# A change to a kernel

A Trainium2 kernel in Tile. Each change is traced through the code before it is run; then its result is given, and at the end why.

## The inputs

From the reference program:

~~~python
D_MODEL = 1024
BATCH = 1
SEQ = 512
DEPTH = 1
N_META = 16
EPS = 1e-6
D_HY = 512
HY_GROUPS = 8
HY_SHORT = 3
HY_EMB = 33
HY_BANDS = (HY_EMB - 1) // 2
HY_FFN = 64
HY_TARGET = 1e-2
HY_DECAY_HI = 0.3
HY_DECAY_LO = 1.5
D_RG = 1024
RG_HEADS = 8
RG_HEAD_DIM = D_RG // RG_HEADS
RG_CONV = 4
RG_C = 8.0
PEER_HEADS = 8
N_KEYS = 128
N_EXPERTS = N_KEYS * N_KEYS
D_KEY = 256
D_HALF = D_KEY // 2
PEER_TOPK = 16
PEER_CHUNK = 16
D_IN = 3 * D_HY + 2 * D_RG + 2 * D_MODEL
kernel_name = 'hybrid_hyena_rglru_peer_encoder'
~~~

The reference program's inputs, by name, type and shape:

~~~text
x: float32 [1, 512, 1024]
meta: float32 [16, 1024]
g_final: float32 [1024]
g_mix: float32 [1, 1024]
w_in: float32 [1, 1024, 5632]
b_gate: float32 [1, 2048]
hy_conv_w: float32 [1, 3, 1536]
hy_conv_b: float32 [1, 1536]
hy_w1: float32 [1, 33, 64]
hy_b1: float32 [1, 64]
hy_w2: float32 [1, 64, 64]
hy_b2: float32 [1, 64]
hy_w3: float32 [1, 64, 1024]
hy_b3: float32 [1, 1024]
hy_freq: float32 [1, 2, 64]
hy_skip: float32 [1, 512]
hy_out: float32 [1, 512, 1024]
rg_conv_w: float32 [1, 2, 4, 1024]
rg_conv_b: float32 [1, 2, 1024]
rg_gate_w: float32 [1, 2, 2, 8, 128, 128]
rg_gate_b: float32 [1, 2, 2, 1024]
rg_lambda: float32 [1, 2, 1024]
rg_out: float32 [1, 1024, 1024]
w_out: float32 [1, 1024, 1024]
g_ffn: float32 [1, 1024]
peer_wq: float32 [1, 1024, 2048]
peer_keys: float32 [1, 8, 2, 128, 128]
peer_u: float32 [1, 16384, 1024]
peer_v: float32 [1, 16384, 1024]
~~~

## The kernel

This version passes the check below. Parts that the changes do not touch are left out, as marked.

~~~python
import math
from contextlib import ExitStack
import numpy as np
import concourse.bass as bass
import concourse.tile as tile
from concourse import mybir
F32 = mybir.dt.float32
F16 = mybir.dt.float16
U32 = mybir.dt.uint32
AF = mybir.ActivationFunctionType
OP = mybir.AluOpType
AX = mybir.AxisListType
PSUM = bass.MemoryType.PSUM
DRAM = bass.MemoryType.DRAM
D = 1024
SEQ = 512
META = 16
L = SEQ + META
# ... lines 19 to 22 left out
NK = 128
TOPK = 16
MAGIC = 12582912.0
FN = 5
FC = 106
# ... lines 28 to 37 stand in the diff
S_C = 64.0
S_E = 16.0
S_Y = 4.0
S_YH = 16.0
S_HO = 1024.0
S_XC = 32.0
S_RGW = 512.0
S_YR = 16.0
S_M = 32.0
S_KEY = 512.0
S_G = 4096.0
S_P = 64.0
S_V = 128.0
VEC = {}
_o = 0
for _n, _c in (('g_mix', 8), ('g_ffn', 8), ('g_final', 8), ('b_gate', 16), ('hy_conv_w', 36), ('hy_conv_b', 12),
# ... lines 54 to 57 left out
class Kernel:
    def __init__(self, ctx, tc, a, out, dbg=None):
        self.ctx, self.tc, self.nc, self.a, self.out = ctx, tc, tc.nc, a, out
        self.dbg = dbg
        self.keep = ctx.enter_context(tc.tile_pool(name="keep", bufs=1))
        self.wp = ctx.enter_context(tc.tile_pool(name="wp", bufs=1))
# ... lines 64 to 69 left out
    def dump(self, name, ap):
        if self.dbg is not None and name in self.dbg:
            self.nc.sync.dma_start(self.dbg[name], ap)
    def split(self, hi, lo, src, s):
        self.nc.scalar.activation(hi, src, AF.Copy, scale=s)
        self.nc.vector.scalar_tensor_tensor(lo, src, s, hi, op0=OP.mult, op1=OP.subtract)
    def mm3(self, ps, lh, ll, rh, rl, first, last):
        mm = self.nc.tensor.matmul
        mm(ps, lh, rh, start=first, stop=False)
# ... lines 79 to 85 stand in the diff
            src, s, n, dst = self.jobs[self.nl]
            t = self.wp.tile([128, D], F32, name="wf", bufs=self.WF)
            self.nc.sync.dma_start(t[:, :n], src)
            self.loaded[self.nl] = t
            self.nl += 1
    def w_prep(self, upto):
        while self.nr <= min(upto, len(self.jobs) - 1):
            i = self.nr
            self.w_load(i)
            src, s, n, dst = self.jobs[i]
            t = self.loaded.pop(i)
            if dst is None:
                h = self.wp.tile([128, 2, D], F16, name="wh", bufs=self.WH)
# ... lines 99 to 101 left out
                hi, lo = dst()
                self.ready[i] = None
            self.split(hi, lo, t[:, :n], s)
            self.nr += 1
            self.w_load(i + self.WF)
# ... lines 107 to 117 stand in the diff
        nc.vector.scalar_tensor_tensor(t, ms, -0.5, y, op0=OP.mult, op1=OP.mult)
        nc.vector.tensor_tensor(t, t, y, OP.mult)
        nc.vector.scalar_tensor_tensor(y, t, 1.5, y, op0=OP.add, op1=OP.mult)
    def norm_apply(self, pool, tag, x, g, rs, dst, n):
        nc = self.nc
        prev = None
        for c in range(9):
            if c < 8:
                nt = pool.tile([128, n], F32, name="nt_" + g, tag=tag, bufs=2)
                nc.vector.scalar_tensor_tensor(nt, x(c), self.vec(g, c), rs, op0=OP.mult, op1=OP.mult)
                nc.scalar.activation(dst[:, 0, c, :], nt, AF.Copy, scale=S_N)
            if prev is not None:
                nc.vector.scalar_tensor_tensor(dst[:, 1, c - 1, :], prev, S_N, dst[:, 0, c - 1, :],
                                               op0=OP.mult, op1=OP.subtract)
            prev = nt
    def vec(self, name, i=0, n=1):
        o, c = VEC[name]
        return self.vt[:, o + i:o + i + n]
    def sin_args(self, pool, ps, bias, freq):
# ... lines 137 to 143 left out
        c2 = float(np.float32(np.round((2 * math.pi - c1) * 2 ** 21) / 2 ** 21))
        c3 = float(np.float32(2 * math.pi - c1 - c2))
# ... lines 146 to 155 left out
        ps = psum.tile([128, 2, 512], F32, name="ps_f", tag="pg")
# ... lines 157 to 162 left out
    def filter_taps(self, p, psum, w3, h2, pq, dec):
# ... lines 164 to 190 left out
        for j in range(FN):
            ps = mms(j)
            if prev is not None:
# ... lines 194 to 198 left out
    def filter_dft(self, p, psum, hy, pq, kri):
        nc, a = self.nc, self.a
        kcs = []
        def load(f):
            if f < FN:
                kc = p.tile([FC, 2, 2, FN, FC], F16, name="kc", bufs=3)
# ... lines 205 to 222 left out
    def flush_evac(self):
        if self.evac is not None:
            f, self.evac = self.evac, None
            f()
    def proj(self, psum, full, evac, bg=()):
# ... lines 228 to 230 left out
        ps = psum.tile([128, 2, 512], F32, name="ps_p", tag="pp")
        n = self.n
        for c in range(8):
            lh, ll = w[:, 0, c * 128:(c + 1) * 128], w[:, 1, c * 128:(c + 1) * 128]
            if full:
                for x, y in ((lh, 0), (lh, 1), (ll, 0)):
                    for h in range(2):
                        nc.tensor.matmul(ps[:, h, :HL], x, n[:, y, c, h * HL:(h + 1) * HL],
                                         start=(c == 0 and x is lh and y == 0), stop=(c == 7 and x is ll))
# ... lines 240 to 245 left out
    def front(self, xt, acc):
        nc, tc, a, keep = self.nc, self.tc, self.a, self.keep
        ctx = ExitStack()
        psum = ctx.enter_context(tc.tile_pool(name="psf", bufs=2, space=PSUM))
        fr = ctx.enter_context(tc.tile_pool(name="fr", bufs=1))
        jobs = self.jobs
        w_in = a["w_in"]
        def add(src, s, n=D, dst=None):
            jobs.append((src, s, n, dst))
# ... lines 255 to 268 left out
        for i in range(4):
            def d(i=i):
                v = p3["rgw"].rearrange("p s u j -> p s (u j)")
                return v[:, 0, i * D:(i + 1) * D], v[:, 1, i * D:(i + 1) * D]
            add(a["rg_gate_w"][:, i * D:(i + 1) * D], S_RGW, D, d)
# ... lines 274 to 282 left out
        for i in range(4):
            jobs.append((a["wq"][i], S_W, D, None))
        for i in range(2):
            jobs.append((a["keys"][:, i * D:(i + 1) * D], S_KEY, D,
                         lambda i=i: (self.ksv[:, 0, i * D:(i + 1) * D], self.ksv[:, 1, i * D:(i + 1) * D])))
        for i in range(4, 16):
            jobs.append((a["wq"][i], S_W, D, None))
        self.u0 = len(jobs)
        for i in range(128):
            jobs.append((a["peer_u"][i], S_W, D, None))
        self.v0 = len(jobs)
        for i in range(128):
            jobs.append((a["peer_v"][i], S_V, D, None))
# ... lines 296 to 298 left out
        n = fr.tile([128, 2, 8, L], F16, name="n", tag="n")
        self.n = n
        y_hy = fr.tile([128, 2, 4, SEQ], F16, name="y_hy")
        p2 = ctx.enter_context(ExitStack())
        hy = p2.enter_context(tc.tile_pool(name="hy", bufs=1))
        kri = []
        pf = ctx.enter_context(ExitStack())
        fp = pf.enter_context(tc.tile_pool(name="filt", bufs=1, side="right"))
        hs = fp.tile([FFN + 1, L + 2 * FFN + 4], F32, name="hs")
        nc.sync.dma_start(hs, a["hy_small"][:, :L + 2 * FFN + 4])
        for c in range(0, 8, 2):
            nc.sync.dma_start(xt[:, c:c + 2, :], a["ht"][:, c:c + 2, :])
        nc.sync.dma_start(self.vt, a["vecs"])
# ... lines 312 to 318 stand in the diff
            setattr(self, name, t)
        h1 = fp.tile([FFN, L], F32, name="h1")
        h2 = fp.tile([FFN + 1, L], F32, name="h2")
        pq = fp.tile([FC, 2, 2, FN, D_HY], F16, name="pq")
        dec = fp.tile([FC, FN, D_HY], F32, name="dec")
# ... lines 324 to 330 left out
        with tc.tile_pool(name="nrm", bufs=1, side="right") as np_:
            pn = psum.tile([128, 2, 512], F32, name="ps_n", tag="pp")
            sq = None
            for c in range(8):
# ... lines 335 to 342 left out
                for h in range(2):
                    nc.tensor.matmul(pn[:, h, :HL], self.ones, t[:, h * HL:(h + 1) * HL], start=c == 0, stop=c == 7)
            self.w_prep(0)
            rs = np_.tile([128, L], F32, name="rs")
            self.rsqrt_mean(np_, pn, L, rs)
            next(mlp[0], None)
            next(mlp[1])
            self.norm_apply(np_, "nt", lambda c: xt[:, c, :], 'g_mix', rs, n, L)
# ... lines 351 to 354 left out
        def conv3(ps, blk, dst, lo):
# ... lines 356 to 358 left out
            nc.scalar.activation(pad[:, 1:L + 1].rearrange("p (h w) -> p h w", h=2), ps[:, :, :HL], AF.Copy,
                                 scale=1.0 / (S_N * S_W))
            m = L - lo
            nc.scalar.activation(dst, pad[:, 1 + lo:1 + lo + m], AF.Identity, scale=self.vec('hy_conv_w', 12 + blk),
                                 bias=self.vec('hy_conv_b', blk))
            for j in (0, 2):
                nc.vector.scalar_tensor_tensor(dst, pad[:, j + lo:j + lo + m], self.vec('hy_conv_w', 12 * j + blk), dst,
# ... lines 366 to 383 left out
        for _ in bg:
            pass
        for _ in dft:
            pass
        pf.close()
        rx = ctx.enter_context(tc.tile_pool(name="rx", bufs=1, side="right"))
        xctx = ctx.enter_context(ExitStack())
        x0 = xctx.enter_context(tc.tile_pool(name="x0p", bufs=1, side="right")).tile([128, 4, SEQ], F32, name="x0")
        sp = self.small_params()
        bg = self.hyena_conv(psum, hy, u, x0, kri, y_hy)
        for i in range(4):
# ... lines 395 to 401 stand in the diff
            self.proj(psum, False, ev_gelu, (bg, sp))
        self.flush_evac()
        for _ in bg:
            pass
        for _ in sp:
# ... lines 407 to 410 left out
        l3 = ctx.enter_context(tc.tile_pool(name="l3", bufs=1))
        rgw = l3.tile([128, 2, 32, 128], F16, name="rgw")
        p3["rgw"] = rgw
        y_rg = l3.tile([128, 2, 8, SEQ], F16, name="y_rg")
        with tc.tile_pool(name="ru", bufs=1, side="right") as ru:
            rgx = {}
            gts = [[], []]
            def ev_r(ps, h):
                t = ru.tile([128, L + 6], F32, name="rgx", bufs=4)
                nc.gpsimd.memset(t[:, 0:3], 0.0)
                nc.gpsimd.memset(t[:, L + 3:L + 6], 0.0)
                nc.scalar.activation(t[:, 3:L + 3].rearrange("p (h w) -> p h w", h=2), ps[:, :, :HL], AF.Copy,
                                     scale=1.0 / (S_N * S_W))
# ... lines 424 to 430 stand in the diff
            for i, (kind, o) in enumerate(seq):
                if i == 2:
                    self.w_prep(rgw_job)
                if i == 3:
                    self.wi += 4
                b = (bg,) if i and int(i * self.RGP) > int((i - 1) * self.RGP) else ()
# ... lines 437 to 441 left out
            for _ in bg:
                pass
        self.dump("yrg", y_rg)
        mp = ctx.enter_context(tc.tile_pool(name="mp", bufs=1, side="right"))
        mg = fr.tile([128, 2, 8, SEQ], F16, name="mg", tag="n")
        for i in range(8):
# ... lines 448 to 458 left out
            ma = mp.tile([128, SEQ], F32, name="ma", bufs=2)
            mb = mp.tile([128, SEQ], F32, name="mb", bufs=2)
# ... lines 461 to 466 left out
        for i in range(8):
# ... lines 468 to 473 left out
            if 2 <= i <= 6:
                nc.vector.tensor_tensor(qs, qs, sq.pop(i - 1), OP.add)
            nc.vector.scalar_tensor_tensor(acc[:, i, :], ps[:, 0, :], 1.0 / (S_M * S_W), xt[:, i, META:],
                                           op0=OP.mult, op1=OP.add)
            sq[i] = mp.tile([128, SEQ], F32, name="sq2", bufs=4)
            nc.scalar.activation(sq[i], acc[:, i, :], AF.Square)
            if i == 0:
                qs = sq.pop(0)
        pn = psum.tile([128, 2, 512], F32, name="ps_n2", tag="pg")
        for k, t in enumerate((qs, sq[6], sq[7])):
            nc.tensor.matmul(pn[:, 0, :], self.ones, t, start=k == 0, stop=k == 2)
        self.rs2 = keep.tile([128, SEQ], F32, name="rs2")
        self.rsqrt_mean(mp, pn, SEQ, self.rs2)
        self.dump("acc", acc)
        ctx.close()
    def small_params(self):
        nc, keep = self.nc, self.keep
        self.hbg = keep.tile([128, 16], F32, name="hbg")
        nc.vector.tensor_scalar(self.hbg, self.vec('b_gate', 0, 16), 0.5, None, op0=OP.mult)
        self.hrb = keep.tile([128, 32], F32, name="hrb")
        nc.vector.tensor_scalar(self.hrb, self.vec('rg_gate_b', 0, 32), 0.5, None, op0=OP.mult)
        yield
        lam = self.vec('rg_lambda', 0, 16)
        def t16(name):
            return keep.tile([128, 16], F32, name=name)
        ab, th, num, den, z, z2, s = (t16("sp%d" % i) for i in range(7))
# ... lines 500 to 502 left out
        nc.scalar.activation(th, ab, AF.Tanh, scale=1.0 / 16)
# ... lines 504 to 508 left out
        for _ in range(3):
# ... lines 510 to 529 left out
    def hyena_conv(self, psum, hy, u, x0, kri, y_hy):
        nc, tc, a = self.nc, self.tc, self.a
        with tc.tile_pool(name="hc", bufs=1, side="right") as p:
# ... lines 533 to 537 left out
            fold = []
            for i in range(4):
                f = p.tile([128, 2, HL], F32, name="fold", bufs=4)
# ... lines 541 to 544 left out
            def tr(s, j):
                pt = psum.tile([128, 2, 512], F32, name="ps_t", tag="pg")
# ... lines 547 to 574 left out
            def inv(i):
                cs = slice(i * 128, (i + 1) * 128)
# ... lines 577 to 621 left out
    def rglru(self, p, psum, rgx, gelus, rgw, y_rg):
        nc = self.nc
        units = [(h, d) for h in range(8) for d in range(2)]
        def conv(h, d):
# ... lines 626 to 628 left out
            def sh(j):
# ... lines 630 to 637 left out
        def gates(h, d, xs):
            out = []
            for g in range(2):
# ... lines 641 to 643 left out
                for wi, (w, y) in enumerate(((lh, 0), (lh, 1), (ll, 0))):
# ... lines 645 to 647 left out
                out.append(ps)
            return out
        def acts(h, d, ps):
            th = []
            for g in range(2):
                un = d * 16 + g * 8 + h
                t = p.tile([128, L], F32, name="th", bufs=3)
                nc.scalar.activation(t.rearrange("p (h w) -> p h w", h=2), ps[g][:, :, :HL], AF.Tanh,
                                     scale=0.5 / (S_XC * S_RGW), bias=self.hrb[:, un:un + 1])
                th.append(t)
            return th
        def unit(h, d, xc, th):
            dh = d * 8 + h
            av = p.tile([128, L], F32, name="av", bufs=5)
            tv = p.tile([128, L], F32, name="tv", bufs=5)
            ix = p.tile([128, L], F32, name="ix", bufs=5)
            nc.scalar.activation(av, th[0], AF.Exp, scale=self.spn[:, dh:dh + 1], bias=self.spn[:, dh:dh + 1])
            nc.scalar.activation(tv, th[0], AF.Tanh, scale=self.sp4[:, dh:dh + 1], bias=self.sp4[:, dh:dh + 1])
# ... lines 666 to 668 left out
            nc.vector.scalar_tensor_tensor(tv, a2, 1.0, tv, op0=OP.add, op1=OP.mult)
            return av, tv, ix
        def batch(h0, us):
            for n, (av, tv, ix) in enumerate(us):
                nc.scalar.activation(tv, tv, AF.Sqrt, scale=0.25)
                e = 0 if n % 2 == 0 else L - 1
                nc.gpsimd.memset(tv[:, e:e + 1], 0.5)
            out = []
            for k in range(2):
                hs = []
                for d in range(2):
                    av, tv, ix = us[2 * k + d]
                    nc.vector.tensor_tensor(ix, ix, tv, OP.mult)
                    hh = p.tile([128, L], F32, name="hh", bufs=3)
                    r = slice(None) if d == 0 else slice(L - 1, None, -1)
                    nc.vector.tensor_tensor_scan(hh[:, r], av[:, r], ix[:, r], 0.0, OP.mult, OP.add)
                    hs.append(hh)
# ... lines 686 to 692 left out
        gp, xq = {}, {}
# ... lines 694 to 696 left out
        for k in range(n + 2):
            th = acts(*units[k - 2], gp.pop(k - 2)) if k >= 2 else None
            if 1 <= k <= n:
                gp[k - 1] = gates(*units[k - 1], xq.pop(k - 1))
            if k < n:
                xq[k] = p.tile([128, 2, L], F16, name="xs", bufs=2)
                self.split(xq[k][:, 0, :], xq[k][:, 1, :], xc[k], S_XC)
            if k >= 2:
                us.append(unit(*units[k - 2], xc.pop(k - 2), th))
            if k + 1 < n:
                xc[k + 1] = conv(*units[k + 1])
            if bat is not None and next(bat, 0) == 0:
# ... lines 709 to 713 left out
        if bat is not None:
            for _ in bat:
                yield
    def pull(self, dve, act):
# ... lines 718 to 720 left out
        while min(b) > 0 and self.bgq:
            c = next(self.bgq[0], None)
            if c is None:
                self.bgq.pop(0)
# ... lines 725 to 727 left out
                d, a = c if isinstance(c, tuple) else (c, 0.0)
                b[0] -= d
                b[1] -= a
    def peer(self, acc):
# ... lines 732 to 738 stand in the diff
        ks = xp.tile([128, 2, 16, 128], F16, name="ks")
        self.ksv = ks.rearrange("p s u j -> p s (u j)")
        w0, u0, v0 = self.w0, self.u0, self.v0
        x2 = xp.tile([128, 2, 8, SEQ], F16, name="x2")
        self.x2 = x2
        sctx = ctx.enter_context(ExitStack())
        psum = sctx.enter_context(tc.tile_pool(name="pss", bufs=1, space=PSUM))
        rctx = ctx.enter_context(ExitStack())
        sp = rctx.enter_context(tc.tile_pool(name="sp", bufs=1, side="right"))
        self.norm_apply(sp, "eq", lambda c: acc[:, c, :], 'g_ffn', self.rs2, x2, SEQ)
# ... lines 749 to 755 stand in the diff
        def scores(h):
            t = qp.tile([128, 2, 4, 128], F32, name="sc", bufs=4)
            for pr in range(2):
                ps = psum.tile([128, 512], F32, name="ps_s", tag="t", bufs=2)
                hp = 2 * h + pr
                for tt in range(4):
                    ts = slice(tt * 128, (tt + 1) * 128)
                    self.mm3(ps[:, ts], q[hp][:, 0, ts], q[hp][:, 1, ts], ks[:, 0, hp, :], ks[:, 1, hp, :],
                             True, True)
                nc.scalar.activation(t[:, pr], ps.rearrange("p (a b) -> p a b", a=4), AF.Copy,
                                     scale=1.0 / (S_N * S_KEY))
            return t
        def half_topk(h, t):
            for pr in range(2):
                for tt in (3, 0, 1, 2):
                    hp = 2 * h + pr
                    self.top16(qp, t[:, pr, tt, :], tv[:, tt, hp, :], ti[:, tt, hp, :], 128)
# ... lines 773 to 775 left out
        for i in range(16):
            w = self.w_get(w0 + i + (2 if i >= 4 else 0))
            ps = psum.tile([128, 512], F32, name="ps_q", tag="s", bufs=3)
            for c in range(8):
                self.mm3(ps, w[:, 0, c * 128:(c + 1) * 128], w[:, 1, c * 128:(c + 1) * 128],
                         x2[:, 0, c, :], x2[:, 1, c, :], c == 0, c == 7)
            if i == 3:
                self.w_prep(w0 + 6)
            if i % 2 == 1 and i >= 3:
                h = i // 2 - 1
                self.bgq.append(half_topk(h, scores(h)))
            q[i] = qp.tile([128, 2, SEQ], F16, name="q", bufs=4)
            self.split(q[i][:, 0, :], q[i][:, 1, :], ps, 1.0 / S_W)
            if i >= 3:
                self.pull(3.2, 3.2)
        def last():
            yield from half_topk(7, scores(7))
            qctx.close()
# ... lines 794 to 811 stand in the diff
                nc.sync.dma_start(sin[b], sd[b])
# ... lines 813 to 826 stand in the diff
        gs = {}
        def gelu(e, ps):
            if e % 2 == 0:
                gs[0] = xp.tile([128, 2, TD], F32, name="gs", bufs=3)
            nc.scalar.activation(gs[0][:, e % 2, :], ps[:, :TD], AF.Gelu_apprx_tanh, scale=1.0 / (S_N * S_W))
            if e % 2 == 1:
                self.dq.append((sd[e // 2], gs[0]))
        prev, credit = None, 0.0
        def spill():
            while self.dq:
                nc.sync.dma_start(*self.dq.pop(0))
        for e in range(128):
# ... lines 839 to 841 left out
            for c in range(8):
                self.mm3(ps[:, :TD], w[:, 0, c * 128:(c + 1) * 128], w[:, 1, c * 128:(c + 1) * 128],
                         x2[:, 0, c, :TD], x2[:, 1, c, :TD], c == 0, c == 7)
# ... lines 845 to 849 left out
            if credit >= 1.0 and self.gidx is not None and self.gq:
# ... lines 851 to 853 left out
            if vp is None and (route not in self.bgq or e == self.ROUTED):
                while route in self.bgq:
                    self.pull(1.0, 1.0)
                spill()
                rctx.close()
                vp = ctx.enter_context(tc.tile_pool(name="vp", bufs=1, side="right"))
                e0 = e
# ... lines 861 to 877 stand in the diff
        for e in range(128 - self.VT):
            pprep(e + 2)
            w = self.w_get(v0 + e)
            pp = pt.pop(e)
            for c in range(8):
                vmm(c, w, pp, e == 0, False)
            credit += rate
# ... lines 885 to 895 stand in the diff
            wl.append((self.w_get(v0 + e), pt.pop(e)))
        fin = ctx.enter_context(tc.tile_pool(name="fin", bufs=1))
        sq, pn, qs = {}, None, None
        ones = self.ones
        for c in range(8):
            for k, (w, pp) in enumerate(wl):
                vmm(c, w, pp, False, k == self.VT - 1)
            if c == 7:
                pn = po.tile([128, SEQ], F32, name="pn", tag="ob0")
                nc.tensor.matmul(pn, ones, qs, start=True, stop=False)
                nc.tensor.matmul(pn, ones, sq[6], start=False, stop=False)
            nc.vector.scalar_tensor_tensor(acc[:, c, :], ob[c], 1.0 / (S_P * S_V), acc[:, c, :],
                                           op0=OP.mult, op1=OP.add)
            if 2 <= c <= 6:
                nc.vector.tensor_tensor(qs, qs, sq.pop(c - 1), OP.add)
            sq[c] = fin.tile([128, SEQ], F32, name="sq3", bufs=4)
            nc.scalar.activation(sq[c], acc[:, c, :], AF.Square)
# ... lines 913 to 924 stand in the diff
    ROUTED = 121
    VLAG = 4
    NA = 4
    NZ = 2
    NB = 0
    GRATE = 0.45
    LAG = 4
    GB = 4
    def gstep(self):
        self.gsteps += 1
        if next(self.gq[0], None) is None:
            self.gq.pop(0)
    def gather(self, table, j):
        r = self.xp.tile([128, D], F32, name="rows", bufs=self.GB)
# ... lines 939 to 963 stand in the diff
                nc.tensor.transpose(pt[:, c * 128:(c + 1) * 128], xg[:, 4 * b + c].rearrange("p s t -> p (s t)"),
                                    self.ident)
# ... lines 966 to 1001 stand in the diff
        nc.vector.max(v[:, 0:8], s)
        nc.vector.match_replace(s2[:, :n], v[:, 0:8], s, -3.0e38)
# ... lines 1004 to 1010 stand in the diff
            idx = p.tile([128, 16, TOPK], F32, name="idx")
            nc.vector.tensor_copy(idx, ti[:, tt])
            idv = idx.rearrange("p (h r) k -> p h r k", r=2)
            nc.vector.tensor_scalar(idv[:, :, 0, :], idv[:, :, 0, :], 128.0, None, op0=OP.mult)
            cd = p.tile([128, 8, NCAND], F32, name="cd")
            py = p.tile([128, 8, NCAND], F32, name="py")
            tvv = tv[:, tt].rearrange("p (h r) k -> p h r k", r=2)
            yield 0.6
            for src, dst in ((tvv, cd), (idv, py)):
                o = 0
                for i0, i1, w in ((0, 1, 16), (1, 2, 8), (2, 3, 5), (3, 4, 4), (4, 5, 3), (5, 8, 2), (8, 16, 1)):
                    r = i1 - i0
                    shp = [128, 8, r, w]
                    nc.vector.tensor_tensor(dst[:, :, o:o + r * w].rearrange("p h (r w) -> p h r w", w=w),
                                            src[:, :, 0, i0:i1, None].to_broadcast(shp),
                                            src[:, :, 1, None, 0:w].to_broadcast(shp), OP.add)
# ... lines 1027 to 1029 left out
            ci = p.tile([128, 8, TOPK], U32, name="ci")
            for h in range(8):
                self.top16(p, cd[:, h, :], cv[:, h, :], ci[:, h, :], NCAND)
# ... lines 1033 to 1035 left out
            ef = p.tile([128, 128], F32, name="ef")
            efv = ef.rearrange("p (h k) -> p h k", h=8)
            for h in range(8):
                eq = p.tile([128, TOPK, NCAND], F32, name="eq", bufs=2)
                shp = [128, TOPK, NCAND]
                nc.vector.tensor_tensor(eq, cif[:, h, :, None].to_broadcast(shp),
                                        iof[:, None, :].to_broadcast(shp), OP.is_equal)
                yield 0.95
                nc.vector.tensor_tensor(eq, eq, py[:, h, None, :].to_broadcast(shp), OP.mult)
# ... lines 1045 to 1048 left out
            nc.vector.tensor_scalar(e12[:, 0, :], ef, 1.0 / 128, -63.5 / 128, op0=OP.mult, op1=OP.add)
            nc.vector.tensor_scalar(e12[:, 0, :], e12[:, 0, :], MAGIC, -MAGIC, op0=OP.add, op1=OP.add)
            nc.vector.scalar_tensor_tensor(e12[:, 1, :], e12[:, 0, :], -128.0, ef, op0=OP.mult, op1=OP.add)
# ... lines 1052 to 1054 left out
            sh = [128, 8, TOPK]
            nc.vector.tensor_tensor(t, cv, cv[:, :, 0:1].to_broadcast(sh), OP.subtract)
            nc.scalar.activation(t, t, AF.Tanh, scale=-0.5)
# ... lines 1058 to 1065 left out
            nc.vector.tensor_tensor(w, w, z[:, :, None].to_broadcast(sh), OP.mult)
            yield 2.4
            yield 0
            pt = psum.tile([128, 512], F32, name="ps_r", tag="t", bufs=2)
            nc.tensor.transpose(pt[:, 0:128], e12[:, 0, :], self.ident)
            nc.tensor.transpose(pt[:, 128:256], e12[:, 1, :], self.ident)
            nc.tensor.transpose(pt[:, 256:384], w.rearrange("p h k -> p (h k)"), self.ident)
            et = p.tile([128, 4, 128], F32, name="et", bufs=2)
            gh = p.tile([128, 128], F16, name="gh", bufs=2)
            nc.scalar.activation(et[:, 0:2, :], pt[:, 0:256].rearrange("p (a b) -> p a b", a=2), AF.Copy)
            nc.scalar.activation(gh, pt[:, 256:384], AF.Copy, scale=S_G)
            nc.vector.tensor_copy(et[:, 2, :], gh)
            nc.vector.scalar_tensor_tensor(et[:, 3, :], pt[:, 256:384], S_G, gh, op0=OP.mult, op1=OP.subtract)
            eT[tt] = et
# ... lines 1080 to 1086 stand in the diff
        pend = []
        evac = []
        late = []
        st = {}
        def flush():
            if evac:
                evac.pop(0)()
            if not pend:
                return
            b, oh = pend.pop(0)
            ps = psum.tile([128, 4, 128], F32, name="ps_gt", tag="gt", bufs=3)
            for k in range(4):
                nc.tensor.matmul(ps[:, k, :], oh[:, k, 0, :], oh[:, k, 1, :], start=True, stop=False)
                nc.tensor.matmul(ps[:, k, :], oh[:, k, 0, :], oh[:, k, 2, :], start=False, stop=True)
            def ev():
                c, o = divmod(4 * b, CH)
                if o == 0:
# ... lines 1104 to 1110 stand in the diff
            t0, n = TOK[tt]
            for b in range(n // 4):
                oh = p.tile([128, 4, 3, 128], F16, name="oh", bufs=self.LAG + 2)
                if na:
                    ab = p.tile([128, self.NA, 128], F16, name="ab", bufs=2)
                while late:
                    o2, k, b1, et2, t = late.pop(0)
                    for s in range(2):
                        nc.scalar.activation(o2[:, k, 1 + s, :], b1, AF.Copy, scale=et2[:, 2 + s, t:t + 1])
                if self.NB:
                    b1 = p.tile([128, 128], F16, name="b1", bufs=2)
                for k in range(4):
                    t = 4 * b + k
                    if k >= na:
                        nc.vector.tensor_scalar(oh[:, k, 0, :], iota, et[:, 1, t:t + 1], None, op0=OP.is_equal)
                    else:
                        nc.scalar.activation(ab[:, k, :], iota, AF.Abs, scale=-1.0, bias=et[:, 1, t:t + 1])
                    if k < self.NB:
                        nc.vector.tensor_scalar(b1, iota, et[:, 0, t:t + 1], None, op0=OP.is_equal)
                        late.append((oh, k, b1, et, t))
                        continue
                    nc.vector.scalar_tensor_tensor(oh[:, k, 1:3, :], iota[:, None, :].to_broadcast([128, 2, 128]),
                                                   et[:, 0, t:t + 1],
                                                   et[:, 2:4, t:t + 1].to_broadcast([128, 2, 128]),
                                                   op0=OP.is_equal, op1=OP.mult)
                if na:
                    nc.scalar.activation(oh[:, :na, 0, :], ab[:, :na, :], AF.Relu, scale=-1.0, bias=self.ones[:, 0:1])
                pend.append((t0 // 4 + b, oh))
# ... lines 1139 to 1142 left out
        TOK = {0: (0, 128), 1: (128, 128), 2: (256, 128), 3: (384, TD - 384)}
        def both(x, y, r):
            c = 0.0
            for v in x:
                yield v
                c += r
                while c >= 1.0 and y is not None:
                    w = next(y, None)
                    if w is None:
# ... lines 1152 to 1155 left out
            if y is not None:
                yield from y
        yield from select(3)
        yield from both(tokens(3), select(0), 2.4)
        yield from both(tokens(0), select(1), 1.0)
        yield from both(tokens(1), select(2), 1.0)
        yield from tokens(2, self.NZ)
        while late:
            o2, k, b1, et2, t = late.pop(0)
            for s in range(2):
                nc.scalar.activation(o2[:, k, 1 + s, :], b1, AF.Copy, scale=et2[:, 2 + s, t:t + 1])
        while pend or evac:
            flush()
            yield 0.1, 0.4
def build(tc, a, out, dbg=None, stop=None):
    with ExitStack() as ctx:
        k = Kernel(ctx, tc, a, out, dbg)
        ctx.enter_context(tc.manual_schedule())
        xt = k.keep.tile([128, 8, L], F32, name="xt")
        acc = xt[:, :, META:]
        k.front(xt, acc)
        if stop == "front":
            return
        k.peer(acc)
def _hl(m, s):
    m = np.asarray(m, np.float64) * s
    hi = m.astype(np.float16)
    return hi, (m - hi.astype(np.float64)).astype(np.float16)
def constants():
    c = {}
    f = np.arange(NF)
    w = np.pi * f / L
    n = np.arange(NF)
    ok = (f[None, :] <= L)
    kd = np.zeros((FC, 2, 2, FN, NF), np.float16)
    for s, fn in enumerate((np.cos, np.sin)):
        m = fn(n[:, None] * w[None, :]) * ok
        for r, v in enumerate(_hl(m, S_C)):
            kd[:, s, r] = v.reshape(FN, FC, NF).transpose(1, 0, 2)
    c["kdft"] = np.ascontiguousarray(kd.reshape(FC, 2, 2, FN, FN, FC).transpose(4, 0, 1, 2, 3, 5))
    m = np.arange(HL) + 0.5
    ud = np.zeros((EC, 2, 2, 3, NF), np.float16)
    iv = np.zeros((FC, 2, 2, FN, HL), np.float16)
    wt = np.where((f == 0) | (f == L), 1.0, 2.0) * (f <= L)
    for s, fn in enumerate((np.cos, np.sin)):
        x = fn(m[:, None] * w[None, :]) * ok
        for r, v in enumerate(_hl(x, S_C)):
            ud[:, s, r] = v.reshape(3, EC, NF).transpose(1, 0, 2)
        y = (x * wt[None, :]).T
        for r, v in enumerate(_hl(y, S_C)):
            iv[:, s, r] = v.reshape(FN, FC, HL).transpose(1, 0, 2)
    c["udft"], c["idft"] = ud, iv
    t32 = np.linspace(0.0, 1.0, L, dtype=np.float32)[:, None]
    wz = np.float32(2.0 * math.pi / L) * np.arange(L, dtype=np.float32)[:, None]
    bands = np.linspace(1e-4, 15, 16, dtype=np.float32)[None, :]
    ph = (bands * wz).astype(np.float64)
    z = np.concatenate([t32, np.cos(ph), -np.sin(ph)], axis=-1).astype(np.float32)
    zt = np.zeros((FFN + 1, L), np.float32)
    zt[:33] = z.T
    c["zt"] = zt
    deltas = np.abs(np.linspace(math.log(1e-2) / 0.3, math.log(1e-2) / 1.5, D_HY, dtype=np.float32))
    dec = np.zeros((NF, D_HY), np.float32)
# ... lines 1218 to 1228 stand in the diff
def layout(i):
    i = {k: np.asarray(v) for k, v in i.items()}
    a = {}
    h = np.concatenate([i["meta"], i["x"][0]], axis=0)
    def cols(v):
        return np.ascontiguousarray(v.reshape(-1, 128).T)
    a["ht"] = np.ascontiguousarray(h.T.reshape(8, 128, L).transpose(1, 0, 2))
    a["vecs"] = np.concatenate([cols(i[k]) for k in VEC], axis=1)
    def lhs(w):
        k, m = w.shape
# ... lines 1239 to 1248 left out
    a["peer_u"] = np.ascontiguousarray(
        i["peer_u"][0].reshape(128, 128, 8, 128).transpose(0, 3, 2, 1).reshape(128, 128, D))
    a["peer_v"] = np.ascontiguousarray(i["peer_v"][0].reshape(128, 128, D))
    a["peer_un"] = np.ascontiguousarray(i["peer_u"][0])
    def rows(v):
        return np.concatenate([v, np.zeros((FFN + 1 - v.shape[0], v.shape[1]), v.dtype)], axis=0)
    hb = np.stack([i["hy_b1"][0], i["hy_b2"][0], i["hy_freq"][0, 0], i["hy_freq"][0, 1]], axis=1)
    c = constants()
    a["hy_small"] = np.concatenate(
        [c.pop("zt"), rows(i["hy_w1"][0]), rows(i["hy_w2"][0]), rows(hb),
         np.concatenate([i["hy_w3"][0], i["hy_b3"][0][None]], axis=0)], axis=1)
    a.update(c)
    return a
def kernel(**inputs):
    import concourse.bacc as _bacc
    from concourse.bass_utils import run_bass_kernel_spmd as _run
# ... lines 1265 to 1267 left out
    for name, v in arrays.items():
        args[name] = nc.dram_tensor("in_" + name, v.shape, mybir.dt.from_np(v.dtype), kind="ExternalInput").ap()
    out = nc.dram_tensor("out_0", (D, SEQ), F32, kind="ExternalOutput").ap()
# ... lines 1271 to 1275 left out
~~~

## The check

Each version is built for the chip and then run in the instruction-level simulator with its race detector on. The run must end, and the outputs must be finite and agree with the reference within bounds. A version can fail by a data race, a semaphore race, a deadlock, NaN or inf, wrong values, a read of memory that it has not written, or a refusal by the build. The simulator fills memory that was never written with NaN and refuses most reads of bytes that still belong to an earlier tile. Tile gives a tile its slot at its first write; tiles of one tag take their slots in the order in which the code first writes them, while other ready work may be reordered; a deadlock over slots is found when the kernel is built.

## Change 1, to the kernel above

~~~diff
--- before.py
+++ after.py
@@ -28,10 +28,13 @@
 NF = FN * FC
 EC = 88
 NCAND = 50
-TG = 64
+BLK = ((64, 64), (48, 16))
+TG = sum(n for _, n in BLK)
 TD = SEQ - TG
 CH = 16
 NCH = TD // CH
+GPAD = 256
+EB = 16
 S_N = 64.0
 S_W = 2048.0
 S_K = 1024.0
@@ -79,7 +82,7 @@
         mm(ps, lh, rl, start=False, stop=False)
         mm(ps, ll, rh, start=False, stop=last)
     WF = 3
-    RGP = 0.95
+    RGP = 0.9
     WH = 4
     def w_load(self, upto):
         while self.nl <= min(upto, len(self.jobs) - 1):
@@ -107,11 +110,12 @@
     def w_get(self, i):
         self.w_prep(i + self.WH - 2)
         return self.ready.pop(i)
-    def rsqrt_mean(self, pool, ps, n, y):
+    def rsqrt_mean(self, pool, ps, n, y, ms=None, t=None):
         nc = self.nc
         halves = 2 if n > 512 else 1
-        ms = pool.tile([128, n], F32, name="ms")
-        t = pool.tile([128, n], F32, name="rt")
+        if pool is not None:
+            ms = pool.tile([128, n], F32, name="ms")
+            t = pool.tile([128, n], F32, name="rt")
         msv = ms.rearrange("p (h w) -> p h w", h=halves)
         nc.vector.tensor_scalar(msv, ps[:, :halves, :n // halves], 1.0 / D, EPS, op0=OP.mult, op1=OP.add)
         nc.scalar.activation(y, ms, AF.Abs_reciprocal_sqrt)
@@ -312,7 +316,7 @@
         self.w_load(2)
         self.ident = keep.tile([128, 128], F32, name="ident")
         nc.sync.dma_start(self.ident, a["ident"])
-        for name, shape, dt in (("iota", [128, 128], F16), ("iof", [128, NCAND], F32), ("sel", [128, 2, 128], F32),
+        for name, shape, dt in (("iota", [128, 128], F16), ("iof", [128, NCAND], F32), ("sel", [128, len(BLK), 256], F32),
                                 ("fold", [128, TG], F32)):
             t = keep.tile(shape, dt, name=name)
             nc.gpsimd.dma_start(t, a[name])
@@ -395,7 +399,7 @@
             self.proj(psum, True, lambda ps, i=i: conv3(ps, i, x0[:, i, :], META), (bg, sp))
         gelus = []
         def ev_gelu(ps):
-            t = rx.tile([128, SEQ], F32, name="gg", bufs=8)
+            t = rx.tile([128, SEQ], F32, name="gg", bufs=10)
             nc.scalar.activation(t, ps[:, 0, :], AF.Gelu_apprx_tanh, scale=1.0 / (S_N * S_W))
             gelus.append(t)
         for i in range(8):
@@ -424,7 +428,7 @@
                 rgx[h] = t
             def ev_g(ps, o):
                 t = l3.tile([128, SEQ], F32, name="ga", bufs=8) if o < 8 else \
-                    rx.tile([128, SEQ], F32, name="gb", tag="gg", bufs=8)
+                    rx.tile([128, SEQ], F32, name="gb", tag="gg", bufs=10)
                 nc.scalar.activation(t, ps[:, 0, :], AF.Tanh, scale=0.5 / (S_N * S_W), bias=self.hbg[:, o:o + 1])
                 gts[o // 8].append(t)
             bg = self.rglru(ru, psum, rgx, gelus, rgw, y_rg)
@@ -732,7 +736,7 @@
         nc, tc, a = self.nc, self.tc, self.a
         ctx = ExitStack()
         dr = ctx.enter_context(tc.tile_pool(name="dr", bufs=1, space=DRAM))
-        gd = dr.tile([NCH, 128, 128, CH], F32, name="gd")
+        gd = dr.tile([NCH, 128, 128 * CH + GPAD], F32, name="gd")
         sd = dr.tile([64, 128, 2, TD], F32, name="sd")
         xp = ctx.enter_context(tc.tile_pool(name="xp", bufs=1))
         self.xp = xp
@@ -749,7 +753,7 @@
         self.dump("x2", x2)
         tv = xp.tile([128, 4, 16, TOPK], F32, name="tv")
         ti = xp.tile([128, 4, 16, TOPK], U32, name="ti")
-        iota, iof, sel, fold = self.iota, self.iof, self.sel, self.fold
+        iota, iof = self.iota, self.iof
         qctx = ctx.enter_context(ExitStack())
         qp = qctx.enter_context(tc.tile_pool(name="qp", bufs=1))
         self.bgq = []
@@ -794,18 +798,24 @@
             self.dump("tv", tv)
             self.dump("ti", ti)
         self.bgq.append(last())
-        route = self.routing(sp, psum, tv, ti, iota, iof, sel, gd)
+        route = self.routing(sp, psum, tv, ti, iota, iof, gd)
         self.bgq.append(route)
         self.gidx = None
         self.gsteps = 0
         self.dq = []
-        self.gq = [self.gather_u(), self.gather_v()]
+        self.gq = [self.gather_u(b) for b in range(len(BLK))] + [self.gather_v(b) for b in range(len(BLK))]
+        self.psum = psum
+        self.ob = None
         vp = None
         gin, sin, pt = {}, {}, {}
-        def gload(b):
-            if b < 16:
-                gin[b] = vp.tile([128, NCH, 8, CH], F32, name="gin", bufs=2)
-                nc.sync.dma_start(gin[b], gd[:, :, 8 * b:8 * b + 8, :].rearrange("c p e t -> p c e t"))
+        def gload(b, parts=((0, EB),)):
+            if b < 128 // EB:
+                if b not in gin:
+                    gin[b] = vp.tile([128, NCH, EB, CH], F32, name="gin", bufs=2)
+                for i, n in parts:
+                    o = CH * (EB * b + i)
+                    nc.sync.dma_start(gin[b][:, :, i:i + n, :].rearrange("p c e t -> p c (e t)"),
+                                      gd[:, :, o:o + CH * n].rearrange("c p n -> p c n"))
         def sload(b):
             if b < 64:
                 sin[b] = vp.tile([128, 2, TD], F32, name="sin", bufs=4)
@@ -813,14 +823,14 @@
         def pprep(e):
             if e >= 128:
                 return
-            if e % 8 == 0:
-                gload(e // 8 + 1)
+            if e % EB == 4:
+                gload(e // EB + 1)
             if e % 2 == 0:
                 sload(e // 2 + 3)
             f = vp.tile([128, TD], F32, name="pf", bufs=2)
             nc.vector.tensor_tensor(f.rearrange("p (c t) -> p c t", c=NCH),
                                     sin[e // 2][:, e % 2, :].rearrange("p (c t) -> p c t", c=NCH),
-                                    gin[e // 8][:, :, e % 8, :], OP.mult)
+                                    gin[e // EB][:, :, e % EB, :], OP.mult)
             pt[e] = vp.tile([128, 2, TD], F16, name="pt", bufs=4)
             nc.scalar.activation(pt[e][:, 0, :], f, AF.Copy)
             nc.vector.tensor_tensor(pt[e][:, 1, :], f, pt[e][:, 0, :], OP.subtract)
@@ -861,17 +871,19 @@
                 for b in range(3):
                     sload(b)
             elif vp is not None and e == e0 + 1:
-                gload(0)
+                gload(0, ((0, 8),))
             elif vp is not None and e == e0 + self.VLAG:
                 pprep(0)
                 pprep(1)
+                gload(0, ((8, EB - 8),))
         gelu(127, prev)
         spill()
         sctx.close()
         po = ctx.enter_context(tc.tile_pool(name="pso", bufs=1, space=PSUM))
         ob = [po.tile([128, SEQ], F32, name="ob%d" % c, tag="ob%d" % c) for c in range(8)]
+        self.ob = ob
         credit = 0.0
-        rate = (2 * TG + 5 - self.gsteps) / 118
+        rate = (2 * TG + 4 * len(BLK) - self.gsteps) / 118
         def vmm(c, w, pp, first, last):
             self.mm3(ob[c][:, :TD], w[:, 0, c * 128:(c + 1) * 128], w[:, 1, c * 128:(c + 1) * 128],
                      pp[:, 0, :], pp[:, 1, :], first, last)
@@ -885,11 +897,7 @@
             while credit >= 1.0 and self.gq:
                 self.gstep()
                 credit -= 1.0
-            if e == 120:
-                assert not self.gq
-                for c in range(8):
-                    nc.tensor.matmul(ob[c][:, TD:], self.acc2[:, c * 128:(c + 1) * 128], fold, start=False, stop=False,
-                                     skip_group_check=True)
+        assert not self.gq
         wl = []
         for e in range(128 - self.VT, 128):
             pprep(e + 2)
@@ -913,12 +921,14 @@
             if c == 0:
                 qs = sq.pop(0)
         nc.tensor.matmul(pn, ones, sq[7], start=False, stop=True)
-        rs = fin.tile([128, SEQ], F32, name="rs3")
-        self.rsqrt_mean(fin, pn[:, None, :], SEQ, rs)
+        r2 = xp.tile([128, D], F32, name="rows", bufs=self.GB)
+        r3 = xp.tile([128, D], F32, name="rows", bufs=self.GB)
+        rs = r2[:, :SEQ]
+        self.rsqrt_mean(None, pn[:, None, :], SEQ, rs, r2[:, SEQ:], r3[:, :SEQ])
         for c in range(8):
-            o = fin.tile([128, SEQ], F32, name="o", bufs=8)
-            nc.vector.scalar_tensor_tensor(o, acc[:, c, :], self.vec('g_final', c), rs, op0=OP.mult, op1=OP.mult)
-            nc.sync.dma_start(self.out[c * 128:(c + 1) * 128, :], o)
+            nc.vector.scalar_tensor_tensor(acc[:, c, :], acc[:, c, :], self.vec('g_final', c), rs,
+                                           op0=OP.mult, op1=OP.mult)
+            nc.sync.dma_start(self.out[c * 128:(c + 1) * 128, :], acc[:, c, :])
         ctx.close()
     VT = 3
     PACE = (3.8, 3.8)
@@ -939,25 +949,36 @@
         self.nc.gpsimd.indirect_dma_start(out=r, out_offset=None, in_=table,
                                           in_offset=bass.IndirectOffsetOnAxis(ap=self.gidx[:, j:j + 1], axis=0))
         return r
-    def gather_setup(self, psum, sel, ef, w):
+    def gather_setup(self, psum, ef, w):
         nc, xp = self.nc, self.xp
         self.gg2 = xp.tile([128, TG], F32, name="gg2")
         self.dots = xp.tile([128, TG], F32, name="dots")
+        gidx = xp.tile([128, TG], U32, name="gidx")
+        o = 0
+        for i, (l0, n) in enumerate(BLK):
+            g = 128 // n
+            ps = psum.tile([128, 512], F32, name="ps_gi", tag="t", bufs=2)
+            for k, src in enumerate((ef, w)):
+                for s in range(g):
+                    nc.tensor.matmul(ps[:, n * k:n * k + n], self.sel[:, i, 128 - s * n:256 - s * n],
+                                     src[:, n * s:n * s + n], start=s == 0, stop=s == g - 1)
+            yield 0
+            nc.vector.tensor_copy(gidx[:, o:o + n], ps[:, 0:n])
+            nc.vector.tensor_copy(self.gg2[:, o:o + n], ps[:, n:2 * n])
+            o += n
+        yield from self.gather_x(psum, 0)
+        self.gidx = gidx
+    def gather_x(self, psum, i):
+        nc, xp, x2 = self.nc, self.xp, self.x2
+        l0, n = BLK[i]
+        g = 128 // n
+        cs = slice(SEQ - 128 + l0, SEQ - 128 + l0 + n)
         self.xn = xp.tile([128, D], F32, name="xn")
-        ps = psum.tile([128, 512], F32, name="ps_gi", tag="t", bufs=2)
-        for k, src in enumerate((ef, w)):
-            for s in range(2):
-                nc.tensor.matmul(ps[:, 64 * k:64 * k + 64], sel[:, s, :], src[:, 64 * s:64 * s + 64],
-                                 start=s == 0, stop=s == 1)
-        yield 0
-        gidx = xp.tile([128, TG], U32, name="gidx")
-        nc.vector.tensor_copy(gidx, ps[:, 0:64])
-        nc.vector.tensor_copy(self.gg2, ps[:, 64:128])
-        xg = xp.tile([128, 8, 2, TG], F32, name="xg", tag="acc2")
-        x2 = self.x2
-        for s in range(2):
-            nc.vector.tensor_tensor(xg[:, :, s, :], x2[:, 0, :, TD:], x2[:, 1, :, TD:], OP.add)
-            yield 0.9
+        xg = xp.tile([128, 8, g, n], F32, name="xg%d" % i, tag="acc2")
+        sh = [128, 8, g, n]
+        nc.vector.tensor_tensor(xg, x2[:, 0, :, None, cs].to_broadcast(sh), x2[:, 1, :, None, cs].to_broadcast(sh),
+                                OP.add)
+        yield 1.2
         for b in range(2):
             pt = psum.tile([128, 512], F32, name="ps_xn", tag="t", bufs=2)
             for c in range(4):
@@ -966,36 +987,50 @@
             yield 0
             nc.scalar.activation(self.xn[:, 512 * b:512 * b + 512], pt, AF.Copy)
             yield 0.1, 0.7
-        self.gidx = gidx
-    def gather_u(self):
+    def gather_u(self, i):
         nc = self.nc
-        rows = [self.gather(self.a["peer_un"], j) for j in range(self.GB - 1)]
+        o = sum(n for _, n in BLK[:i])
+        n = BLK[i][1]
+        rows = [self.gather(self.a["peer_un"], o + j) for j in range(self.GB - 1)]
         yield 2.0
+        if i:
+            yield from self.gather_x(self.psum, i)
         junk = self.xp.tile([128, D], F32, name="junk", tag="acc2")
-        for j in range(TG):
-            if j + self.GB - 1 < TG:
-                rows.append(self.gather(self.a["peer_un"], j + self.GB - 1))
+        for j in range(n):
+            if j + self.GB - 1 < n:
+                rows.append(self.gather(self.a["peer_un"], o + j + self.GB - 1))
             nc.vector.scalar_tensor_tensor(junk, rows.pop(0), 1.0, self.xn, op0=OP.mult, op1=OP.mult,
-                                           accum_out=self.dots[:, j:j + 1])
+                                           accum_out=self.dots[:, o + j:o + j + 1])
             yield 1.15
-        nc.scalar.activation(self.dots, self.dots, AF.Gelu_apprx_tanh, scale=1.0 / S_N)
-        nc.vector.tensor_tensor(self.dots, self.dots, self.gg2, OP.mult)
+        d = self.dots[:, o:o + n]
+        nc.scalar.activation(d, d, AF.Gelu_apprx_tanh, scale=1.0 / S_N)
+        nc.vector.tensor_tensor(d, d, self.gg2[:, o:o + n], OP.mult)
         yield 0.1
-    def gather_v(self):
+    def gather_v(self, i):
         nc = self.nc
-        self.acc2 = self.xp.tile([128, D], F32, name="acc2", tag="acc2")
+        o = sum(n for _, n in BLK[:i])
+        l0, n = BLK[i]
+        acc2 = self.xp.tile([128, D], F32, name="acc2", tag="acc2")
         tab = self.a["peer_v"].rearrange("e p d -> (e p) d")
-        rows = [self.gather(tab, j) for j in range(self.GB - 1)]
-        for j in range(TG):
-            if j + self.GB - 1 < TG:
-                rows.append(self.gather(tab, j + self.GB - 1))
+        rows = [self.gather(tab, o + j) for j in range(self.GB - 1)]
+        for j in range(n):
+            if j + self.GB - 1 < n:
+                rows.append(self.gather(tab, o + j + self.GB - 1))
             r = rows.pop(0)
+            d = self.dots[:, o + j:o + j + 1]
             if j == 0:
-                nc.vector.tensor_scalar(self.acc2, r, self.dots[:, 0:1], None, op0=OP.mult)
+                nc.vector.tensor_scalar(acc2, r, d, None, op0=OP.mult)
             else:
-                nc.vector.scalar_tensor_tensor(self.acc2, r, self.dots[:, j:j + 1], self.acc2,
-                                               op0=OP.mult, op1=OP.add)
+                nc.vector.scalar_tensor_tensor(acc2, r, d, acc2, op0=OP.mult, op1=OP.add)
             yield 1.15
+        while self.ob is None:
+            yield 0.0
+        yield 0.0
+        t = SEQ - 128 + l0
+        for c in range(8):
+            nc.tensor.matmul(self.ob[c][:, t:t + n], acc2[:, c * 128:(c + 1) * 128], self.fold[:, o:o + n],
+                             start=False, stop=False, skip_group_check=True)
+        yield 0.0
     def top16(self, p, s, v, ix, n):
         nc = self.nc
         s2 = p.tile([128, 128], F32, name="s2", bufs=2)
@@ -1004,7 +1039,7 @@
         nc.vector.max_index(ix[:, 0:8], v[:, 0:8], s)
         nc.vector.max(v[:, 8:16], s2[:, :n])
         nc.vector.max_index(ix[:, 8:16], v[:, 8:16], s2[:, :n])
-    def routing(self, p, psum, tv, ti, iota, iof, sel, gd):
+    def routing(self, p, psum, tv, ti, iota, iof, gd):
         nc = self.nc
         eT = {}
         def select(tt):
@@ -1080,7 +1115,7 @@
             if tt == 3:
                 yield 0.5
                 yield 0
-                yield from self.gather_setup(psum, sel, ef, w.rearrange("p h k -> p (h k)"))
+                yield from self.gather_setup(psum, ef, w.rearrange("p h k -> p (h k)"))
             if self.dbg is not None and "et" in self.dbg:
                 nc.sync.dma_start(self.dbg["et"][tt], et)
             yield 0.5
@@ -1104,7 +1139,7 @@
                     st[c] = p.tile([128, 128, CH], F32, name="stg", bufs=3)
                 nc.scalar.activation(st[c][:, :, o:o + 4].rearrange("p e t -> p t e"), ps, AF.Copy, scale=S_P / S_G)
                 if o == CH - 4:
-                    self.dq.append((gd[c].rearrange("p e t -> p (e t)"), st.pop(c).rearrange("p e t -> p (e t)")))
+                    self.dq.append((gd[c, :, :128 * CH], st.pop(c).rearrange("p e t -> p (e t)")))
             evac.append(ev)
         def tokens(tt, na=self.NA):
             et = eT[tt]
@@ -1218,11 +1253,13 @@
     dec[:L] = np.exp((-t32 * deltas).astype(np.float64))
     c["dec"] = np.ascontiguousarray(dec.reshape(FN, FC, D_HY).transpose(1, 0, 2))
     c["ident"] = np.eye(128, dtype=np.float32)
-    sel = np.zeros((128, 2, 128), np.float32)
-    sel[64 + np.arange(64), 0, np.arange(64)] = 1.0
-    sel[64 + np.arange(64), 1, 64 + np.arange(64)] = 1.0
+    sel = np.zeros((128, len(BLK), 256), np.float32)
+    fold = []
+    for i, (l0, n) in enumerate(BLK):
+        sel[l0 + np.arange(n), i, 128 + np.arange(n)] = 1.0
+        fold.append(np.tile(np.eye(n), (128 // n, 1)))
     c["sel"] = sel
-    c["fold"] = np.concatenate([np.eye(64), np.eye(64)], axis=0).astype(np.float32) * np.float32(S_P * S_V)
+    c["fold"] = np.concatenate(fold, axis=1).astype(np.float32) * np.float32(S_P * S_V)
     c["iota"] = np.broadcast_to(np.arange(128, dtype=np.float16), (128, 128)).copy()
     c["iof"] = np.broadcast_to(np.arange(NCAND, dtype=np.float32), (128, NCAND)).copy()
     return c
~~~

### Trace

1. Hunks in order.
 - Constants: `BLK = ((64, 64), (48, 16))`, so `TG` = 80, `TD` = 432, `NCH` = 27; new `GPAD` = 256 and `EB` = 16.
 - `RGP` goes to 0.9. `rsqrt_mean` takes caller buffers. `sel` becomes [128, 2, 256] and `fold` [128, 80]. Tag `gg` goes from 8 to 10 slots.
 - `gd` is [27, 128, 2304]. `gq` now holds four generators; `self.psum` and `self.ob` are added.
 - `gload` and `pprep` work in groups of 16; `gin` is [128, 27, 16, 16], and its first group is loaded in two parts.
 - The v loop: new `rate`; the fold matmuls move into `gather_v`; `assert not self.gq` now follows the loop.
 - Tail: `rows` slots serve as scratch and the output goes in place in `acc`.
 - `gather_setup`, `gather_x`, `gather_u(i)`, `gather_v(i)` per block; `routing` signature; chunk store to `gd[c, :, :128 * CH]`; host `sel` and `fold`.

2. Selection matrices. The host sets `sel[l0 + k, i, 128 + k] = 1`. The stationary slice `128 - s*n : 256 - s*n` puts that one at column m = s*n + k. The output row s*n + k then holds `src[l0 + k, n*s + t]`.
 - Block 0: s = 0, 1; slices 128:256 and 64:192. Block 1: s = 0..7; the last slice is 16:144. All lie inside 256.
 - Do the two groups of one bank clear each other? The k = 0 group ends before the k = 1 group starts. By the Trainium skill's PSUM page, `first_mm` clears bits and not data, so columns 0:n keep their sums. Closed.

3. `gather_x`. For block 0, `cs` = 448:512 and g = 2; for block 1, `cs` = 432:448 and g = 8. `xg` is [128, 8, g, n], 1024 floats in both, and `"p s t -> p (s t)"` gives 128 columns whose row order s*n + t equals that of `gidx`. Broadcast operands have three free dims. Both are SBUF tensors on VectorE. Legal.

4. Fold. `np.tile(np.eye(n), (128 // n, 1))` is [128, n]; concatenated, [128, 80]. Block columns o:o+n are 0:64 and 64:80. The outputs go to `ob[c]` columns 448:512 and 432:448, which `vmm` (`:TD`, 432) never writes. The e = 0 matmul with `start` clears the whole bank's bits, and the fold matmul comes in a gstep after that trip's `vmm`, so it overwrites on clear bits. Closed.

5. `gin` groups. `gload(0, ((0, 8),))`, later `((8, 8),)`, write disjoint halves before e = 8 is read. `pprep` at e = 4, 20, ... 100 loads groups 1 to 7; e = 116 asks for 8 and is refused by `b < 128 // EB`. Slot reuse: group 2 is loaded at e = 20, after group 0's last read in `pprep(15)`. Each chunk row is 2048 elements, with o + CH*n at most 2048. Closed. `gin` doubles to about 54 KiB for both slots; the space total cannot be formed from the printed lines.

6. Tag `acc2`, one slot: xg0, junk, xg1, junk, acc2 of block 0, acc2 of block 1. The generators run one after another, so each first write follows the last access of the previous tile in program order. `xn` is likewise rewritten only after `gather_u(0)` ends. No slot cycle appears.

7. Which PSUM pool does block 1 use? `gather_u(1)` runs `yield from self.gather_x(self.psum, i)`, which calls `psum.tile(..., name="ps_xn", tag="t", bufs=2)` in pool `pss`. That pool is closed by `sctx.close()` before the v loop; `po` then takes tags `ob0` to `ob7`, eight banks of 2 KiB, all of PSUM. Is `gather_x(1)` certain to finish before the close? Count the `next` calls.
 - `gather_u(0)`: 1 (`yield 2.0`) + 64 + 1 (`yield 0.1`) + 1 for the end = 67.
 - `gather_u(1)`: call 1 yields 2.0. Calls 2 to 6 are the five yields of `gather_x` (1.2, then 0 and (0.1, 0.7) twice). The second `ps_xn` tile is used at call 4 and copied out at call 6 or before; then 16 + 1 + 1. Total 24.
 So the last `ps_xn` transpose needs 67 + 4 = 71 gsteps in the u loop. `GRATE = 0.45` is unchanged. At 0.45 per trip, 128 trips would give at most 57. The line that adds to `credit` is left out, so this alone is not certain.

8. Does the schedule drain by `assert not self.gq`?
 - `gather_v(0)`: 64 + `yield 0.0` before the matmuls + `yield 0.0` after + end = 67.
 - `gather_v(1)`: 16 + 2 + 1 = 19.
 - Total: 67 + 24 + 67 + 19 = 177 calls.
 The v loop starts with `credit = 0.0`, runs `range(128 - self.VT)` = 125 trips, and adds `rate = (2 * TG + 4 * len(BLK) - self.gsteps) / 118` = (168 - g)/118, with g the gsteps of the u loop. Calls made: floor(125 (168 - g)/118). Calls needed: 177 - g, or more if any were spent in `while self.ob is None`.
 - g = 0: made 177, needed 177.
 - g = 16: made floor(161.02) = 161, needed 161.
 - g = 17: made floor(159.96) = 159, needed 160. Short.
 - g = 45: made floor(130.3) = 130, needed 132. Short.
 - g = 57: made floor(117.6) = 117, needed 120. Short.
 - g = 73: made floor(100.6) = 100, needed 104. Short.
 Check against the old code: total 67 + 65 = 132, formula 133, assert at e = 120 after 121 trips: g = 45 gives floor(90.2) = 90 against 87 needed. The old margin held; the new formula omits nine calls.

9. Combine steps 7 and 8. With g at most 16, the assert can hold, but `gather_x(1)` then runs in the v loop and allocates from the closed `pss` with every bank owned by `po`. With g of 17 or more, `self.gq` is not empty after the loop and `assert not self.gq` fires. No value of g escapes both, provided the left-out lines around `if credit >= 1.0 and self.gidx is not None and self.gq:` advance the generators through `gstep`, the printed counting method. Those lines cannot be checked.

10. Remaining places. `rsqrt_mean(None, ...)` uses `r2` and `r3` in distinct byte ranges, all written before being read. In-place `acc` is read by the same instruction that writes it and then stored. `dots` and `gg2` slices use the same o:o+n as `gidx`. None adds a fault.

11. Weighing. Arithmetic, layout and slots are sound. The step accounting is not: 177 calls against a budget built on 168, and a PSUM pool used by a generator that may outlive it. Either way the kernel stops while it is being built, by the assertion or by an allocation in a closed, full PSUM. The forecast is a refusal at build.

Verdict before the run: the build refuses it (chance of passing: 12 in 100).

### Result

The version was refused by the build.

~~~text
AssertionError: assertion failed: !self.released
  line 898, in peer: self.gstep()
  line 945, in gstep: if next(self.gq[0], None) is None:
  line 997, in gather_u: yield from self.gather_x(self.psum, i)
  line 983, in gather_x: pt = psum.tile([128, 512], F32, name="ps_xn", tag="t", bufs=2)
~~~

## Trying a fix

Steps 7 and 9 found it: line 898's `gstep` belongs to the v loop, so `gather_u` (997) reached `gather_x` (983) after `sctx.close()`, and `!self.released` names pool `pss`. Block 1 must be transposed before that close; a DRAM copy spares SBUF. Step 8's short budget is mended too.

~~~diff
--- before.py
+++ after.py
@@ -739,4 +739,5 @@
         gd = dr.tile([NCH, 128, 128 * CH + GPAD], F32, name="gd")
         sd = dr.tile([64, 128, 2, TD], F32, name="sd")
+        self.xd = dr.tile([128, D], F32, name="xd")
         xp = ctx.enter_context(tc.tile_pool(name="xp", bufs=1))
         self.xp = xp
@@ -805,5 +806,4 @@
         self.dq = []
         self.gq = [self.gather_u(b) for b in range(len(BLK))] + [self.gather_v(b) for b in range(len(BLK))]
-        self.psum = psum
         self.ob = None
         vp = None
@@ -884,5 +884,5 @@
         self.ob = ob
         credit = 0.0
-        rate = (2 * TG + 4 * len(BLK) - self.gsteps) / 118
+        rate = (2 * TG + 6 * len(BLK) - self.gsteps) / 118
         def vmm(c, w, pp, first, last):
             self.mm3(ob[c][:, :TD], w[:, 0, c * 128:(c + 1) * 128], w[:, 1, c * 128:(c + 1) * 128],
@@ -967,4 +967,6 @@
             nc.vector.tensor_copy(self.gg2[:, o:o + n], ps[:, n:2 * n])
             o += n
+        yield from self.gather_x(psum, 1)
+        nc.sync.dma_start(self.xd[:, :], self.xn)
         yield from self.gather_x(psum, 0)
         self.gidx = gidx
@@ -995,5 +997,6 @@
         yield 2.0
         if i:
-            yield from self.gather_x(self.psum, i)
+            self.xn = self.xp.tile([128, D], F32, name="xn")
+            self.nc.sync.dma_start(self.xn, self.xd[:, :])
         junk = self.xp.tile([128, D], F32, name="junk", tag="acc2")
         for j in range(n):
~~~

Every `ps_xn` tile is now made during routing, while `pss` is open. The single `xn` slot passes from block 1 to its store, to block 0, then to the reload, in program order; Tile orders the DRAM copy. Calls fall to 67 + 19 + 67 + 19 = 172, which the new budget equals, so 125 trips should drain `self.gq`. SBUF gains nothing, but doubled `gin`, the fold matmuls and the reordered tail may hide another fault. Chance of passing: 77 in 100.

The patched version was refused by the build.

~~~text
ValueError: Not enough space for pool "ru" with 64.0625 kb per partition, max_allocated=0 in MemoryType.SB. There was 63.5 kb per partition left
  Pool allocated at kernel.py:419
  line 1312, in kernel: build(tc, args, out)
  line 1209, in build: with ExitStack() as ctx:
~~~

### A second try, on top of the first

The first fault is gone: the trace of `peer` got past the released pool and the assertion, and a space fault that it hid now shows. Pool `ru` needs 64.0625 KiB and 63.5 are left, 0.5625 too few. In what lives beside `ru`, the change added 4 KiB for two `gg` slots, 1 KiB for `sel` (256 to 512 floats) and 0.0625 for `fold`, so 4.5 KiB were spare before. A repair must free 576 bytes while `ru` lives. Fewer `gg` slots could meet a slot cycle at the lower `RGP`. `sel` is read only in `gather_setup`, yet sits in `keep` throughout. Loading its 2 KiB into `sp`, which closes after routing, frees them here and again under `vp`, and leaves the routing total as it was.

~~~diff
--- before.py
+++ after.py
@@ -317,6 +317,5 @@
         self.ident = keep.tile([128, 128], F32, name="ident")
         nc.sync.dma_start(self.ident, a["ident"])
-        for name, shape, dt in (("iota", [128, 128], F16), ("iof", [128, NCAND], F32), ("sel", [128, len(BLK), 256], F32),
-                                ("fold", [128, TG], F32)):
+        for name, shape, dt in (("iota", [128, 128], F16), ("iof", [128, NCAND], F32), ("fold", [128, TG], F32)):
             t = keep.tile(shape, dt, name=name)
             nc.gpsimd.dma_start(t, a[name])
@@ -751,4 +750,6 @@
         rctx = ctx.enter_context(ExitStack())
         sp = rctx.enter_context(tc.tile_pool(name="sp", bufs=1, side="right"))
+        self.sel = sp.tile([128, len(BLK), 256], F32, name="sel")
+        nc.gpsimd.dma_start(self.sel, a["sel"])
         self.norm_apply(sp, "eq", lambda c: acc[:, c, :], 'g_ffn', self.rs2, x2, SEQ)
         self.dump("x2", x2)
~~~

With 2 KiB out of `keep`, 65.5 KiB are left for `ru`, which needs 64.0625. The last read of `sel` is in `gather_setup`, which must end before `rctx.close()`, and Tile orders its load before the matmuls. The routing pools are no larger in sum, and `vp` gains 2 KiB against its doubled `gin`. Pools placed after `ru` have not been shown to fit, and the run itself is untried, so a further fault remains possible. Chance of passing: 70 in 100.

The patched version passed the check.

The run confirms that both block transposes belong before the close of `pss`, and that `sel` in `sp` makes room for `ru`; nothing was run on a chip. The patch cures both faults for the check. It gives up the late transposes of block 1 and adds a store and reload of `xn` through DRAM. The new `rate` was not tested alone. Using fewer `gg` slots was another place for the space, also untried.

## Why change 1 failed

A tile can be taken only while its pool is open. The message gives that rule, and the code places the close between the u loop and the v loop. In the kernel before the change, the transposes sat inside `gather_setup`, driven by `route`, which the u loop drains (`while route in self.bgq`) before `sctx.close()`.

The second rule is space: pools that are open together share one partition's bytes, and a tile in `keep` counts against every phase, however briefly it is read. Before the change the front phase had room to spare; the wider `sel`, the wider `fold` and the two `gg` slots used it up. The build reported this only after the tracing of `peer` had ended, so the released pool hid it.

On a chip. The build refuses this version, so no program exists and nothing reaches a chip.

The trace in hindsight. The forecast was right; step 7 decided it, with the close of `pss` against the generator's call count.

Step 7 is false in "used at call 4" and "67 + 4 = 71": the first `ps_xn` tile of block 1 is taken at call 3 of `gather_u(1)`, the second at call 5, so at gsteps 70 and 72. Step 9's "With g of 17 or more" the assert "fires" is false for g = 17 to 71: there the released pool is met first.

The rate of 0.45 per trip rested on a left-out line. Step 8's budget recounts correctly, 177 calls against 168, but that shortfall was never the reported fault. The patched version needs 172 calls, which even change 1's own formula covers for g up to 100, so its new `rate` adds margin.

Step 5's "Each chunk row is 2048 elements" leaves out `GPAD`: a row of `gd` has 2304 elements, of which the first 2048 are written and read, so its bound on the loads holds. Step 5 left the space total open for `gin`. The space fault lay elsewhere, in the front phase: step 1 listed the growth of `sel`, `fold` and `gg`, and no step added it up.

To carry over. When a change moves a tile allocation into a lazily stepped generator, count the steps to that allocation and compare them with the point where its pool is closed. Add up the bytes of every tile that the change enlarges, in each phase in which it lives.
